# A change to a kernel

A Trainium2 kernel in raw Bass. Each change is traced through the code before it is run; then its result is given, and at the end why.

## The inputs

From the reference program:

~~~python
D_MODEL = 1024
BATCH = 1
SEQ = 256
DEPTH = 2
DEC_BATCH = 8
DEC_SEQ = 1
PAST_LEN = 2048
PAGE_SIZE = 128
F32 = jnp.float32
EPS = 1e-6
CHUNK = 128
N_EVEN = (DEPTH + 1) // 2
N_ODD = DEPTH // 2
D_FF = 2816
SSD_D_INNER = 2 * D_MODEL
SSD_HEAD_DIM = 64
SSD_HEADS = SSD_D_INNER // SSD_HEAD_DIM
SSD_GROUPS = 4
SSD_D_STATE = 128
SSD_CONV = 4
SSD_CONV_CH = SSD_D_INNER + 2 * SSD_GROUPS * SSD_D_STATE
RET_HEADS = 4
RET_QK = D_MODEL
RET_V = 2 * D_MODEL
RET_DK = RET_QK // RET_HEADS
RET_DV = RET_V // RET_HEADS
ROPE_BASE = 10000.0
AB_SIZES = (SSD_D_INNER, SSD_CONV_CH, SSD_HEADS, RET_QK, RET_QK, RET_V, RET_V)
IN_AB = sum(AB_SIZES)
M_HEADS = 4
M_QK = D_MODEL // 2
M_V = D_MODEL
M_DK = M_QK // M_HEADS
M_DV = M_V // M_HEADS
C_SIZES = (M_QK, M_QK, M_V, M_HEADS, M_HEADS, M_V)
IN_C = sum(C_SIZES)
MEM_LEN = 256
X_HEADS = 4
X_HEAD_DIM = D_MODEL // X_HEADS
kernel_name = 'hybrid_ssd_retention_mlstm_macaron_step'
~~~

The reference program's inputs, by name, type and shape:

~~~text
x_prompt: float32 [1, 256, 1024]
x_sample: float32 [8, 1, 1024]
cache_mem_k: float32 [2, 8, 256, 4, 256]
cache_mem_v: float32 [2, 8, 256, 4, 256]
state_conv: float32 [1, 8, 3, 3072]
state_ssm: float32 [1, 8, 32, 64, 128]
state_ret: float32 [1, 8, 4, 256, 512]
state_mlstm_c: float32 [1, 8, 4, 128, 256]
state_mlstm_n: float32 [1, 8, 4, 128]
state_mlstm_m: float32 [1, 8, 4]
mem_prompt: float32 [1, 256, 1024]
norm_ffn1: float32 [2, 1024]
w_ffn1_in: float32 [2, 1024, 5632]
w_ffn1_out: float32 [2, 2816, 1024]
norm_mix: float32 [2, 1024]
w_in_ab: float32 [1, 1024, 11296]
ssd_conv_w: float32 [1, 4, 3072]
ssd_conv_b: float32 [1, 3072]
ssd_dt_bias: float32 [1, 32]
ssd_a_log: float32 [1, 32]
ssd_d: float32 [1, 32]
ssd_norm: float32 [1, 2048]
w_out_ab: float32 [1, 4096, 1024]
w_in_c: float32 [1, 1024, 3080]
mlstm_i_bias: float32 [1, 4]
mlstm_f_bias: float32 [1, 4]
mlstm_norm: float32 [1, 1024]
w_out_c: float32 [1, 1024, 1024]
norm_xattn: float32 [2, 1024]
norm_mem: float32 [2, 1024]
w_xq: float32 [2, 1024, 1024]
w_xkv: float32 [2, 1024, 2048]
w_xo: float32 [2, 1024, 1024]
norm_ffn2: float32 [2, 1024]
w_ffn2_in: float32 [2, 1024, 5632]
w_ffn2_out: float32 [2, 2816, 1024]
norm_final: float32 [1024]
~~~

## The kernel

This version passes the check below. Parts that the changes do not touch are left out, as marked.

~~~python
from contextlib import ExitStack
import numpy as np
import concourse.bass as bass
from concourse import mybir
F32 = mybir.dt.float32
F32R = mybir.dt.float32r
ALU = mybir.AluOpType
ACT = mybir.ActivationFunctionType
AX = mybir.AxisListType.X
P = 128
D = 1024
KD = D // P
NP = 256
NS = 8
T = NP + NS
FF = 2816
KF = FF // P
# ... lines 18 to 22 left out
RH, RDK, RDV = 4, 256, 512
# ... lines 24 to 28 left out
def build(nc, A, O):
    with ExitStack() as ctx:
        sem_of = lambda name: ctx.enter_context(nc.semaphore(name))
        base = (nc.sbuf_base + 63) // 64 * 64
        top = [base]
        def place(name, shape, dt=F32, at=None):
# ... lines 35 to 46 left out
        ident = place("ident", [P, P])
        ones = place("ones", [P, P])
# ... lines 49 to 62 left out
        norm_at = top[0]
# ... lines 64 to 73 left out
        REG = top[0]
        psum = ctx.enter_context(nc.psum_tensor("psum", [P, 8, 512], F32))
        SSB = 4
        landed = [sem_of(f"landed{i}") for i in range(SLOTS)]
# ... lines 78 to 85 left out
        h_ready = sem_of("h_ready")
# ... lines 87 to 95 left out
        xss_done = sem_of("xss_done")
        xsd_done = sem_of("xsd_done")
# ... lines 98 to 103 left out
        stored = {"sp": sem_of("stored_sp"), "pool": sem_of("stored_pool")}
# ... lines 105 to 108 left out
        tot = dict(nx=0, xq=0, xacc=0, chunk=0, use=0, ffn=0, gate=0, stores=0, sq=0, grp=0, app=0, xt=0, tp=0)
# ... lines 110 to 116 left out
        stages = []
        class Stage:
            def sp(S, e): pass
            def pe(S, e): pass
            def act(S, e): pass
            def dve(S, e): pass
            def pool(S, e): pass
        def walk(eng, n, fn, last=0, first=0):
# ... lines 125 to 142 left out
        pending = []
        class Linear(Stage):
# ... lines 145 to 264 left out
            def act(S, e):
                S.both(e, Linear.split_hi, S.eact, "act")
# ... lines 267 to 272 stand in the diff
            def dve(S, e):
                S.base = count["lin"]
# ... lines 275 to 308 left out
        def residual(W, n, kt, tiles, parts, rhs, scale, gcol, ready=None, cpu=1, hooks=None, by_token=False, kwise=None, final=None, kready=None):
# ... lines 310 to 345 left out
            def pool(S, e):
# ... lines 347 to 352 stand in the diff
                    l = i * (4 // cpu) + u
                    par = (S.use0 + u) % 2
                    at = slice(0, 2) if tiles == 2 else slice(par, par + 1)
                    e.wait_ge(bank_free, i * (4 // cpu) + (S.use0 + u + 3))
                    e.wait_ge(acc_done, l + (a0 + 1))
                    xs = x[:, bass.ds(l * tiles, tiles), :]
# ... lines 359 to 365 stand in the diff
                e.tensor_scalar(dst[:, bass.ds(l * 2, 2), :], psum[:, 2 * par:2 * par + 2, 0:n], scale, None,
                                ALU.mult).then_inc(bank_free, 1)
            return dve
        rstd_two = rstd1[:, :, :].to_broadcast([P, 2, T])
        def scaled_out(dst, scale=1.0):
            def dve(e, l, par, use):
                e.scalar_tensor_tensor(out=dst[:, bass.ds(l * 2, 2), :], in0=psum[:, 2 * par:2 * par + 2, 0:T], scalar=scale, in1=rstd_two,
                                       op0=ALU.mult, op1=ALU.mult).then_inc(bank_free, 1)
# ... lines 374 to 454 left out
            def __init__(S):
                S.n, S.acc = tot["nx"], tot["xacc"]
                stages.append(S)
# ... lines 458 to 465 left out
            def act(S, e):
                e.wait_ge(xss_done, S.n)
                nc.scalar.activation(rstd1[:, 0, :], psum[:, 5, 0:T], ACT.Sqrt, scale=1.0 / D, bias=eps).then_inc(xsd_done, 1)
# ... lines 469 to 497 left out
            def act(S, e): S.run(e, 0)
            def dve(S, e): S.run(e, 1)
        def mv(e, par, out, src, scale=None):
# ... lines 501 to 638 left out
            def dve(S, e):
                e.wait_ge(tok, 6)
                link(e, "dve", e.tensor_copy(rstd1[:, 0, :], psum[:, SSB, 0:T]))
        class Gains(Stage):
            def __init__(S):
                S.t = turned()
                stages.append(S)
            def act(S, e):
                S.t(e)
            def dve(S, e):
                S.t(e)
        items = [([(p1[:, :], 112, P, 0)], lambda e, bank, par: mv(e, par, g1[:, 16:112], bank[:, 16:112])),
                 ([(p2[:, :], 120, P, 0)], lambda e, bank, par: mv(e, par, g2[:, :], bank[:, 0:120]))]
# ... lines 652 to 654 left out
        rows_turned, rows_hi, rows_lo = sem_of("rows_turned"), sem_of("rows_hi"), sem_of("rows_lo")
# ... lines 656 to 680 left out
        def spread72(e, out, b, rows):
            return e.matmul(out, sel[0:72, b:b + 1].to_broadcast([72, P]), rows, start=True, stop=True)
# ... lines 683 to 685 left out
        def ffn(layer, w_in, w_out, gcol, first=False, final=None, turns={}, side=({}, {})):
# ... lines 687 to 689 left out
            def act(e, l, par, use):
                e.wait_ge(gate_scaled, l + (q0 + 1))
                nc.scalar.activation(sg[:, par, :], sg[:, par, :], ACT.Silu).then_inc(gate_ready, 1)
# ... lines 693 to 706 left out
                def dve(S, e):
                    for q, n in kept:
                        e.wait_ge(q, n)
            stages.append(Wait())
            after_norm(w_in, KF, two_cols(w_in, 0, FF), stat=(lambda: stages.append(HeadRstd())) if first else None, act=act, dve=dve,
                       mid={1: [HeadSpread()]} if first else {}, hooks={2: gains_turn} if first else side[0])
            class HReady(Stage):
# ... lines 714 to 720 stand in the diff
            def start(n):
# ... lines 722 to 738 left out
        def all_of(*ws):
            return lambda e: [w(e) for w in ws] and None
        def at_least(s, n):
            return lambda e: e.wait_ge(s, n)
        SB = 5
        s_in = [sem_of(f"s_in{i}") for i in range(SB)]
# ... lines 745 to 754 stand in the diff
            R2 = R1 + 32 * T * 4
            xbc = place("xbc", [P, CT, T], at=R0)
# ... lines 757 to 795 left out
            conv_u = sem_of("conv_u")
            conv_own = sem_of("conv_own")
            conv_seq = sem_of("conv_seq")
# ... lines 799 to 832 left out
                def __init__(S, l):
                    S.l = l
# ... lines 835 to 839 left out
                def __init__(S, l):
                    S.l = l
# ... lines 842 to 882 left out
                def dve(S, e):
                    e.wait_ge(consts, CONSTS)
                    link(e, "dve", e.tensor_tensor(rot[:, :, :], rot[:, :, :], rstd1[:, :, :].to_broadcast([P, 4, T]), ALU.mult))
# ... lines 886 to 984 left out
            dte_ready = sem_of("dte_ready")
# ... lines 986 to 1020 left out
                def __init__(S, j4):
                    S.j4 = j4
# ... lines 1023 to 1056 left out
                def __init__(S, rest):
                    S.rest = rest
# ... lines 1059 to 1086 left out
                def pe(S, e):
                    ssd_sums(e, 0)
            TURNS = (0, 3, 2, 1)
            class SSDHeads(Stage):
                def __init__(S, s):
                    S.s = s
# ... lines 1093 to 1167 left out
                def dve(S, e):
                    for j in (14, 15):
                        ssd_out_pair(e, j)
# ... lines 1171 to 1176 left out
            qs = place("qs", [P, 8, NS], at=R2 + 37376)
            gs = place("gs", [P, 16, NS], at=R2 + 37760)
            ks = place("ks", [P, 8, NS], at=R2 + 38784)
# ... lines 1180 to 1190 stand in the diff
                items.append(([(vf[:, t + q // 2, (q % 2) * P:(q % 2 + 1) * P], P, P, (q % 2) * 256 + (q // 2) * P) for q in range(4)],
                              lambda e, bank, par, t=t: mv(e, par, v_tm[:, :, t * P:(t + 2) * P], bank.rearrange("p (b n) -> p b n", b=2))))
# ... lines 1193 to 1205 left out
            dec_done = sem_of("dec_done")
            bcb_done = sem_of("bcb_done")
            h_new = sem_of("h_new")
            hy_done = sem_of("hy_done")
            ssd_out = sem_of("ssd_out")
            qk_made = sem_of("ret_qk_made")
            st_view = lambda t, u: t[0, u // 2].rearrange("(j two) d n -> (two d) j n", two=2)[:, 8 * (u % 2):8 * (u % 2) + 8, :]
            class SampleStart(Stage):
                def dve(S, e):
# ... lines 1215 to 1223 stand in the diff
                def load(S, e, u):
                    e.dma_start(hb[:, u % 4, :, :], st_view(A["state_ssm"], u)).then_inc(hb_in[u % 4], 16)
                def pool(S, e):
                    u = S.u
                    if u == 0:
                        e.wait_ge(y_done, 32)
# ... lines 1230 to 1276 stand in the diff
                                               1.0, 0.0, ALU.mult, ALU.add, ysm[:, 8 * (u % 2) + j, b:b + 1]).then_inc(hy_done, 1)
# ... lines 1278 to 1288 stand in the diff
            ro_out = sem_of("ret_out_copied")
            rS_done = sem_of("ret_state_done")
# ... lines 1291 to 1293 left out
                def __init__(S, h, before):
                    S.h, S.before = h, before
# ... lines 1296 to 1311 left out
                def __init__(S, n):
                    S.n = n
# ... lines 1314 to 1328 left out
            class RetState(Stage):
                def __init__(S, i, before):
                    S.i, S.before = i, before
                def pe(S, e):
# ... lines 1333 to 1337 left out
                    m.then_inc(rS_done, 1)
                def act(S, e):
                    i = S.i
                    e.wait_ge(rS_done, i + 1)
                    if i >= 2:
                        e.wait_ge(rS_stored[i % 2], 16 * (i // 2))
# ... lines 1344 to 1350 stand in the diff
            s_new = sem_of("ret_s_new")
            s_used = sem_of("ret_s_used")
            qk_sum = sem_of("ret_qk_sum")
# ... lines 1354 to 1360 stand in the diff
            N_RET = NS * RH
            QC = 0
# ... lines 1363 to 1369 stand in the diff
                    e.wait_ge(rS_done, 2 * RH)
                    for i in range(SB - 1):
                        load_s(e, i)
                    e.wait_ge(ssd_out, 1)
                    load_s(e, SB - 1)
            class RetStart(Stage):
                def pe(S, e):
                    e.wait_ge(qk_made, 1)
                    e.wait_ge(hy_done, 8 * (2 * NS - 1))
                    for d in range(2):
                        m = e.matmul(psum[:, 5, QC:QC + 32], ones[:, :], qks[:, d:8:2, :], start=d == 0, stop=d == 1)
                    m.then_inc(qk_sum, 1)
                def dve(S, e):
# ... lines 1383 to 1392 stand in the diff
                e.tensor_copy(qm[:, h % 2, :, 0:64:9], qs[:, 2 * h:2 * h + 2, :]).then_inc(q_set, 1)
            class RetItem(Stage):
                def __init__(S, i):
                    S.i = i
                def pool(S, e):
                    j = S.i + SB
                    if j < N_RET:
                        e.wait_ge(s_used, S.i + 1)
                        load_s(e, j)
                def pe(S, e):
# ... lines 1403 to 1409 stand in the diff
                            e.wait_ge(rr_copied, h)
# ... lines 1411 to 1507 stand in the diff
            def gated_late(dst, stash, q0, final, ready=None):
# ... lines 1509 to 1528 left out
                    def dve(S, e):
                        mul(e, final - 1, (tot_use0 + final - 1) % 2)
                tot_use0 = tot["use"]
                return act, dve, Last()
            y_gated = sem_of("y_gated")
# ... lines 1534 to 1536 left out
            class SSDOut(Stage):
                def dve(S, e):
                    e.wait_ge(hy_done, 16 * NS)
# ... lines 1540 to 1550 stand in the diff
                      [RetValues(2), RetState(1, after_scores(1))],
# ... lines 1552 to 1571 left out
                def __init__(S, h):
                    S.h = h
# ... lines 1574 to 1583 left out
                def __init__(S):
                    S.grp = tot["grp"]
# ... lines 1586 to 1601 left out
                def act(S, e):
                    e.wait_ge(ret_tail, 2)
                    nc.scalar.activation(sqs, r8, ACT.Square).then_inc(ret_tail, 1)
            class RetSplit(Stage):
# ... lines 1606 to 1620 left out
                def act(S, e):
# ... lines 1622 to 1624 left out
                    nc.scalar.activation(rh_[:, :, NP:T], r8, ACT.Copy).then_inc(ret_tail, 1)
            t4 = lambda G: slice(4 * G, 4 * G + 4)
            def y_stat(G):
                first = lambda e, t: (e.wait_ge(ssd_out, 1), e.wait_ge(y_gated, 1), [e.wait_ge(q, 64) for q in rS_stored]) if t == 0 else None
                return behind(lambda: Stat(xbc[:, t4(G), :], 1, 4, rstd4[:, G:G + 1, :], first if G == 0 else None))
# ... lines 1630 to 1638 stand in the diff
            ret_at[1] = [SSDEnd(15), SSDOut()]
# ... lines 1640 to 1649 left out
                def pe(S, e):
                    e.wait_ge(hy_done, 16 * NS)
# ... lines 1652 to 1665 left out
            hook[7] = [g_last]
            Linear(W, 8, KD, 2, by_cols(W, 9248), (xnh, xnl), act=ag, dve=dg, late=True, mid={c: ret_at[2 * c] for c in range(8)}, ahead=ahead,
# ... lines 1668 to 1677 stand in the diff
                    v = dst[:, 0:16 * P].rearrange("p (k n) -> p k n", k=16)
                    src = Wo[half * 2048:(half + 1) * 2048, :].rearrange("(k p) n -> p k n", p=P)
# ... lines 1680 to 1693 left out
        X = {n: sem_of("x_" + n) for n in ("mem_in", "score", "nmax", "exp", "prob", "pv", "oh", "ol", "qb", "kused", "smax", "sexp", "sprob",
# ... lines 1695 to 1699 left out
        def cross_buffers():
            R = REG
# ... lines 1702 to 1727 left out
        def cross(layer):
            B = type("B", (), xbuf)
# ... lines 1730 to 1742 left out
                def dve(S, e):
                    for q, n in kept:
                        e.wait_ge(q, n)
# ... lines 1746 to 1774 left out
                def __init__(S, b):
                    S.b = b
                    S.bank = 4 + 2 * (b % 2)
# ... lines 1778 to 1847 left out
                def __init__(S, b):
                    S.b = b
# ... lines 1850 to 1865 left out
                def dve(S, e):
                    e.wait_ge(X["spv"], NS * (lc + 1))
                    e.tensor_copy(B.ost[0:104, :], psum[0:104, 4, 0:XD]).then_inc(X["ost"], 1)
# ... lines 1869 to 1883 left out
                def __init__(S, h):
                    S.h = h
# ... lines 1886 to 1908 left out
                def __init__(S, h0):
                    S.h0 = h0
# ... lines 1911 to 1922 left out
                def __init__(S, h):
                    S.h = h
# ... lines 1925 to 1944 left out
                        e.tensor_tensor(B.ol[:, i, 0:NP], psum[:, 6 + i % 2, 0:NP], B.oh[:, i, 0:NP].bitcast(F32), ALU.subtract).then_inc(X["ol"], 1)
# ... lines 1946 to 1965 left out
        def mixer_c():
            W = A["w_in_c"][0]
            R = REG
# ... lines 1969 to 2009 left out
            needs = lambda name, n: lambda e: need(e, name, n)
# ... lines 2011 to 2020 stand in the diff
            class Load(Stage):
# ... lines 2022 to 2062 left out
                    on(e.tensor_scalar(cols[0:4, 46:47], gr[:, 7, NP - 1:NP], -1.0, None, ALU.mult), "rows")
# ... lines 2064 to 2101 left out
                    on(e.tensor_tensor(qm[:, :, 0:64:9], q[:, :, NP:T], fib[:, :, 0:NS], ALU.mult), "qm")
            class Scores(Stage):
                def __init__(S, h):
                    S.h = h
# ... lines 2106 to 2143 left out
                def __init__(S, j):
                    S.j = j
# ... lines 2146 to 2197 left out
                def __init__(S, h):
                    S.h = h
# ... lines 2200 to 2238 left out
                def __init__(S, h, before):
                    S.h, S.before = h, before
# ... lines 2241 to 2267 left out
                def __init__(S, h, before):
                    S.h, S.before = h, before
# ... lines 2270 to 2291 left out
                def __init__(S, p):
                    S.p = p
# ... lines 2294 to 2311 left out
                def __init__(S, p, before=None):
                    S.p, S.before = p, before
# ... lines 2314 to 2400 left out
                def __init__(S, last):
                    S.t, S.n, S.gates = (slice(6, 8), 11, 4) if last else (slice(0, 6), 8, 3)
# ... lines 2403 to 2412 left out
                def __init__(S, wait):
                    S.wait = wait
                def pe(S, e):
                    S.wait(e)
# ... lines 2417 to 2492 left out
            def __init__(S, t):
                S.t = t
# ... lines 2495 to 2501 left out
            def act(S, e):
                nc.scalar.activation(cols[:, 58:59], ones[:, 0:1], ACT.Sqrt)
        class LastNorm(Stage):
            def __init__(S):
                S.n, S.acc, S.bank = tot["nx"], tot["xacc"], 2 * (tot["use"] % 2)
                stages.append(S)
# ... lines 2508 to 2526 left out
        class Final(Stage):
            def __init__(S):
                S.n, S.t0 = tot["nx"], tot["tp"]
                stages.append(S)
# ... lines 2531 to 2541 left out
            def sp(S, e):
                a, d = (S.t0 + 1) // 2, S.t0 // 2
                for half in range(2):
                    c = slice(half * 512, (half + 1) * 512)
                    e.wait_ge(tpa, a + half + 1)
                    store(e, "sp", O[0][0, 0:P, c], ytok[:, 0, c])
                    e.wait_ge(tpd, d + half + 1)
                    store(e, "sp", O[0][0, P:NP, c], ytok[:, 1, c])
# ... lines 2550 to 2567 stand in the diff
        block = ctx.enter_context(nc.Block())
# ... lines 2569 to 2592 left out
OUTS = [(1, NP, D), (NS, 1, D), (2, 1, MEM, XH, XD), (2, 1, MEM, XH, XD), (1, 1, 3, CONV_CH), (1, NS, 3, CONV_CH),
# ... lines 2594 to 2600 left out
    half = RDK // 2
# ... lines 2602 to 2609 left out
    end = np.stack([np.exp((NP - 1 - b * P - np.arange(P)) * g) for g in lg for b in range(2)], 1).astype(np.float32)
    return {"c_ident": np.eye(P, dtype=np.float32), "c_mask": mask, "c_rot": rot, "c_dtab": dtab, "c_tail": end}
def kernel(**inputs):
# ... lines 2613 to 2615 left out
    arrays, A = {}, {}
    for name, a in {**inputs, **constants()}.items():
        a = np.ascontiguousarray(a)
        arrays[f"in_{name}"] = a
        A[name] = nc.dram_tensor(f"in_{name}", a.shape, mybir.dt.from_np(a.dtype), kind="ExternalInput").ap()
    O = [nc.dram_tensor(f"out_{i}", shape, F32, kind="ExternalOutput").ap() for i, shape in enumerate(OUTS)]
# ... lines 2622 to 2624 left out
~~~

## The check

Each version is built for the chip and then run in the instruction-level simulator with its race detector on. The run must end, and the outputs must be finite and agree with the reference within bounds. A version can fail by a data race, a semaphore race, a deadlock, NaN or inf, wrong values, a read of memory that it has not written, or a refusal by the build. The simulator fills memory that was never written with NaN and refuses most reads of bytes that still belong to an earlier tile.

## Change 1, to the kernel above

~~~diff
--- before.py
+++ after.py
@@ -267,6 +267,8 @@
             def pool(S, e):
                 if S.epool:
                     S.epool(S, e)
+                    if S.cpu == 2:
+                        return
                 for l in range(S.n):
                     S.hook("pool", e, 0, l, S.mid)
                     S.hook("pool", e, 0, l)
@@ -347,6 +349,8 @@
                 e.wait_ge(bank_free, u0 + 2)
                 e.memset(acc[:, :, :], 0.0).then_inc(acc_done, 1)
                 def add(i, r):
+                    if cpu == 2:
+                        S.hook("pool", e, i, r)
                     if r % cpu != cpu - 1:
                         return
                     u = r // cpu
@@ -359,7 +363,7 @@
                     e.tensor_tensor(sq[:, at, :], xs, xs, ALU.mult).then_inc(xs_ready, 1)
                     e.wait_ge(xs_ready, l + (q0 + 1))
                     e.tensor_tensor(acc[:, at, :], acc[:, at, :], sq[:, at, :], ALU.add).then_inc(acc_done, 1)
-                walk(e, S.n, add)
+                walk(e, S.n, add, first=max([0] + [l + 1 for l in S.hooks]) if cpu == 2 else 0)
             return Linear(W, n, kt, tiles, parts, rhs, ready=ready, act=act, dve=dve, cpu=cpu, pool=pool, hooks=hooks, straight=True, kwise=kwise, kready=kready)
         def copy_out(dst, scale=1.0, n=T):
             def dve(e, l, par, use):
@@ -714,7 +718,7 @@
                 def pe(S, e):
                     e.wait_ge(h_ready, f0 + KF + 2)
             residual(w_out, 2 * KD, KF // 2, 1, by_rows(w_out, KF // 2), (Hh, Hl), 0.5, gcol,
-                     ready=at_least(h_ready, f0 + KF // 2 + 2), cpu=2, hooks={0: [HReady()] + side[1].get(0, []), **{c: w for c, w in side[1].items() if c}, **turns}, by_token=True, final=final)
+                     ready=at_least(h_ready, f0 + KF // 2 + 2), cpu=2, hooks={c: ([HReady()] if c == 0 else []) + side[1].get(c, []) + turns.get(c, []) for c in {0, *side[1], *turns}}, by_token=True, final=final)
         G_FFN1, G_MIX, G_X, G_MEM, G_FFN2, G_FIN, G_SSD, G_M = 0, 16, 32, 48, 64, 80, 88, 104
         def gated(dst, func):
             q0 = tot["gate"]
@@ -745,10 +749,13 @@
         s_out = [sem_of(f"s_out{i}") for i in range(SB)]
         s_buf = lambda i: i % SB
         ret_moves = [16 * len([i for i in range(NS * RH) if s_buf(i) == k]) for k in range(SB)]
-        LB = 8
+        LB, AHEAD = 6, 3
+        KEEP = REG + 80128
+        LATE = [16 * len([n for n in range(16) if n % LB == k]) for k in range(LB)]
         steps_over = []
         hb_moves = []
         deferred = []
+        ring_at = []
         def mixer_ab():
             W = A["w_in_ab"][0]
             R0, R1 = REG, REG + CT * T * 4
@@ -1180,11 +1187,18 @@
             qks = place("qks", [P, 8, NS], at=R2 + 39040)
             qkb = place("qkb", [P, RH, NS], at=R2 + 39296)
             k_tm = place("k_tm", [P, 2, 1024], at=R0 + 16 * T * 4)
-            BC = place("BC", [72, 2, 512], F32R, at=norm_at)
+            BC = place("BC", [72, 512], F32R, at=norm_at)
+            deck = place("deck", [P, 16, NS], at=norm_at + 3200)
+            bcp = place("bcp", [P, 4, NS], at=norm_at + 3712)
+            bcs = place("bcs", [P, 4, NS], at=norm_at + 3840)
+            bcol = place("bcol", [P, 4, NS], at=R2 + 39424)
+            keep_x = place("keep_x", [P, 16, NS], at=KEEP)
+            keep_d = place("keep_d", [P, 16, NS], at=KEEP + 512)
+            keep_b = place("keep_b", [P, 64 + 32], at=KEEP + 1024)
             jk = place("jk", [P, 4, P], at=norm_at + 4096)
             ysm = place("ysm", [P, 16, NS], at=norm_at + 6144)
             rst = place("rst", [P, 2, 512], at=tab_at)
-            bc_rows = Rows72(xbc[:, 16:24, :], BC.rearrange("p q n -> p (q n)"), 8, 4, all_of(qkv_out, at_least(y_out_, 16)))
+            bc_rows = Rows72(xbc[:, 20:24, :], BC, 4, 5, all_of(qkv_out, at_least(y_out_, 16)))
             bc_rows_ready = tot["rows"]
             items = []
             for t in range(0, 16, 2):
@@ -1215,9 +1229,20 @@
                     e.wait_ge(dte_ready, 1)
                     e.wait_ge(xbc_ready, 13)
                     link(e, "dve", e.tensor_tensor(xdt[:, :, :], xbc[:, 0:16, NP:T], dtE[:, :, 0:NS], ALU.mult))
+                    e.tensor_copy(deck[:, :, :], dtE[:, :, NS:2 * NS])
+                    e.tensor_copy(bcol[:, :, :], xbc[:, 16:20, NP:T])
+                    e.tensor_tensor(bcp[:, :, :], xbc[:, 16:20, NP:T], xbc[:, 20:24, NP:T], ALU.mult)
                     e.tensor_copy(qs[:, :, :], qf[:, :, NP:T])
                     e.tensor_copy(ks[:, :, :], kf[:, :, NP:T])
                     e.tensor_tensor(qks[:, :, :], qf[:, :, NP:T], kf[:, :, NP:T], ALU.mult).then_inc(qk_made, 1)
+            class SampleSums(Stage):
+                def pe(S, e):
+                    e.wait_ge(qk_made, 1)
+                    e.matmul(psum[:, 4, 0:32], ones[:, :], bcp[:, :, :].rearrange("p g b -> p (g b)"), start=True, stop=True).then_inc(qk_sum, 1)
+            class SampleSumsOut(Stage):
+                def dve(S, e):
+                    e.wait_ge(qk_sum, 1)
+                    e.tensor_copy(bcs[:, :, :], psum[:, 4, 0:32].rearrange("p (g b) -> p g b", g=4)).then_inc(qk_made, 1)
             class SSDSample(Stage):
                 def __init__(S, u):
                     S.u = u
@@ -1230,47 +1255,27 @@
                         for i in range(4):
                             S.load(e, i)
                     if 1 <= u < 2 * NS - 3:
-                        e.wait_ge(hb_out[(u - 1) % 4], 16 * ((u - 1) // 4 + 1))
                         e.wait_ge(hy_done, 8 * u)
                         S.load(e, u + 3)
-                def act(S, e):
-                    u, b = S.u, S.u // 2
-                    if u == 0:
-                        e.wait_ge(dte_ready, 1)
-                    if u >= 2:
-                        S.keep(e, u - 2)
-                    e.wait_ge(hb_in[u % 4], 16 * (u // 4 + 1))
-                    for j in range(8):
-                        v = hb[:, u % 4, j, :]
-                        jj = 8 * (u % 2) + j
-                        ins = nc.scalar.activation(v, v, ACT.Copy, scale=dtE[:, jj, NS + b:NS + b + 1])
-                    ins.then_inc(dec_done, 1)
-                def keep(S, e, u):
-                    e.wait_ge(h_new, u + 1)
-                    e.dma_start(st_view(O[7], u), hb[:, u % 4, :, :]).then_inc(hb_out[u % 4], 16)
                 def pe(S, e):
                     u = S.u
                     if u == 0:
                         e.wait_ge(rows_lo, bc_rows_ready)
+                    if u == 1:
+                        e.wait_ge(qk_made, 2)
                     if u >= 2:
                         e.wait_ge(hy_done, 8 * (u - 1))
                     c = 256 * (u % 2)
-                    spread72(e, psum[:, 5 - u % 2, :].rearrange("p (q n) -> p q n", q=2), u // 2, BC[:, :, c:c + 256]).then_inc(bcb_done, 1)
+                    spread72(e, psum[:, 5 - u % 2, 0:256], u // 2, BC[:, c:c + 256]).then_inc(bcb_done, 1)
                 def dve(S, e):
                     if S.u >= 1:
-                        S.update(e, S.u - 1)
-                def update(S, e, u):
+                        S.read(e, S.u - 1)
+                def read(S, e, u):
                     b = u // 2
                     e.wait_ge(bcb_done, u + 1)
-                    e.wait_ge(dec_done, u + 1)
+                    e.wait_ge(hb_in[u % 4], 16 * (u // 4 + 1))
                     for j in range(8):
-                        v, n = hb[:, u % 4, j, :], (j // 4) * P
-                        ins = e.scalar_tensor_tensor(out=v, in0=psum[:, 5 - u % 2, n:n + P], scalar=xdt[:, 8 * (u % 2) + j, b:b + 1],
-                                                     in1=v, op0=ALU.mult, op1=ALU.add)
-                    ins.then_inc(h_new, 1)
-                    e.wait_ge(h_new, u + 1)
-                    for j in range(8):
-                        n, c = 8 * u + j, 256 + (j // 4) * P
+                        n, c = 8 * u + j, (j // 4) * P
                         if n >= 4:
                             e.wait_ge(hy_done, n - 3)
                         e.tensor_tensor_reduce(jk[:, j % 4, :], hb[:, u % 4, j, :], psum[:, 5 - u % 2, c:c + P],
@@ -1278,11 +1283,8 @@
             class SSDEnd(SSDSample):
                 def pool(S, e): pass
                 def pe(S, e): pass
-                def act(S, e):
-                    S.keep(e, 2 * NS - 2)
-                    S.keep(e, 2 * NS - 1)
-                def dve(S, e):
-                    S.update(e, 2 * NS - 1)
+                def dve(S, e):
+                    S.read(e, 2 * NS - 1)
             rs_done = sem_of("ret_scores")
             ra_ready = sem_of("ret_att")
             ro_done = sem_of("ret_out_done")
@@ -1344,7 +1346,7 @@
                     nc.scalar.activation(rst[:, i % 2, :], psum[:, 6, :], ACT.Copy).then_inc(rS_out, 1)
                     e.wait_ge(rS_out, i + 1)
                     e.dma_start(O[8][0, 0, i // 2, (i % 2) * P:(i % 2 + 1) * P, :], rst[:, i % 2, :]).then_inc(rS_stored[i % 2], 16)
-            sb = place("sb", [P, SB, 2, 512], at=R2 + 16896)
+            sb = [place(f"sb{i}", [P, 2, 512], at=R0 + 16 * T * 4 + 4096 if i == 1 else R2 + 16896 + 4096 * i) for i in range(SB)]
             buf = s_buf
             sdec = sem_of("ret_decayed")
             vb_done = sem_of("ret_vb")
@@ -1354,7 +1356,7 @@
             rr_turned = sem_of("ret_rows_turned")
             q_set, rr_copied, ret_tail = sem_of("ret_q_set"), sem_of("ret_rows_copied"), sem_of("ret_tail")
             qm = place("qm", [P, 2, 2, 64], at=rstdm_at)
-            rrow = place("rrow", [P, RH, 512], at=R0 + 16 * T * 4)
+            rrow = place("rrow", [P, RH, 256], at=R0 + 16 * T * 4)
             gam = [1.0 - 2.0 ** (-5 - h) for h in range(RH)]
             item = lambda i: (i % NS, i // NS)
             sv = lambda t, i: t[0, i % NS, i // NS].rearrange("(two p) n -> p two n", two=2)
@@ -1363,7 +1365,7 @@
             lane = lambda d, half: slice(32 * (2 * d + half), 32 * (2 * d + half) + NS)
             part_of = lambda h: slice((h % 2) * 256, (h % 2) * 256 + 256)
             def load_s(e, i):
-                e.dma_start(sb[:, buf(i), :, :], sv(A["state_ret"], i)).then_inc(s_in[buf(i)], 16)
+                e.dma_start(sb[buf(i)][:, :, :], sv(A["state_ret"], i)).then_inc(s_in[buf(i)], 16)
             class RetLoad(Stage):
                 def pool(S, e):
                     e.wait_ge(ro_done, 2 * RH)
@@ -1383,10 +1385,10 @@
                     link(e, "dve", e.memset(qm[:, :, :, :], 0.0))
                     for h in range(2):
                         set_q(e, h)
-                    e.wait_ge(qk_sum, 1)
+                    e.wait_ge(qk_sum, 2)
                     link(e, "dve", e.tensor_copy(qkb[:, :, :], psum[:, 5, QC:QC + 32].rearrange("p (h b) -> p h b", h=RH)))
                     e.memset(psum[:, 5, :], 0.0).then_inc(qk_made, 1)
-                    e.wait_ge(qk_made, 2)
+                    e.wait_ge(qk_made, 3)
                     v = vf[:, :, NP:T].rearrange("p (h t) b -> p h t b", h=RH)
                     e.tensor_tensor(v, v, qkb[:, :, :].unsqueeze(2).to_broadcast([P, RH, 4, NS]), ALU.mult)
             def set_q(e, h):
@@ -1403,7 +1405,7 @@
                     i = S.i
                     b, h = item(i)
                     if i == 0:
-                        e.wait_ge(qk_made, 2)
+                        e.wait_ge(qk_made, 3)
                     if b == 0:
                         e.wait_ge(q_set, h + 1)
                         if h >= 1:
@@ -1411,97 +1413,159 @@
                     e.wait_ge(s_in[buf(i)], 16 * (i // SB + 1))
                     for d in range(2):
                         for half in range(2):
-                            m = e.matmul(psum[lane(d, half), 5, part_of(h)], qm[:, h % 2, d, b * NS:(b + 1) * NS], sb[:, buf(i), d, half * 256:half * 256 + 256],
+                            m = e.matmul(psum[lane(d, half), 5, part_of(h)], qm[:, h % 2, d, b * NS:(b + 1) * NS], sb[buf(i)][:, d, half * 256:half * 256 + 256],
                                          start=b == 0, stop=b == NS - 1)
                     m.then_inc(s_used, 1)
             keep_v = place("keep_v", [P, 64 + 128], at=norm_at + 2 * T * 4)
             keep_k = place("keep_k", [P, 8, NS], at=norm_at + 2 * T * 4 + 768)
-            later = place("later", [P, LB, 2, 512], at=REG + 57344)
-            late_in, late_out = s_in[0:4] + hb_in, s_out[0:4] + hb_out
-            late_base = ret_moves[0:4] + [64] * 4
-            late_out_base = [0] * 4 + [64] * 4
-            v_late = place("v_late", [72, 2048], F32R, at=REG + 49152)
+            ring = s_in + hb_in[0:1], s_out + hb_out[0:1]
+            late_decayed, late_spread, late_updated = conv_u, conv_own, conv_seq
+            B_late = place("B_late", [72, 512], F32R, at=REG + 49152)
+            v_late = [place("v_late0", [72, 1024], F32R, at=REG + 51200), place("v_late1", [72, 1024], F32R, at=REG + 67232)]
+            late_bufs = [[place(f"late{q}_{k}", [P, 1024], at=at + 4096 * k) for k in range(LB)] for q, at in enumerate((REG + 55296, REG + 71328))]
             class RetKeep(Stage):
                 def dve(S, e):
                     e.memset(keep_v[:, 0:64], 0.0)
                     e.tensor_copy(keep_v[:, 64:192].rearrange("p (t b) -> p t b", b=NS), vf[:, :, NP:T])
                     link(e, "dve", e.tensor_copy(keep_k[:, :, :], ks[:, :, :]))
-            class LateRows(Rows72):
-                def __init__(S, ready):
-                    S.dst, S.n, S.bank0, S.ready = v_late, 4, 6, ready
+            class LateRow(Rows72):
+                def __init__(S, src, dst, bank, ready=None):
+                    S.src, S.dst, S.bank0, S.ready, S.n = src, dst, bank, ready, 1
                     S.r0 = tot["rows"]
-                    tot["rows"] += S.n
-                def pe(S, e):
-                    S.ready(e)
-                    for j in range(S.n):
-                        if j >= 2:
-                            e.wait_ge(rows_lo, S.r0 + j - 1)
-                        for q in range(4):
-                            t = 4 * j + q
-                            e.transpose(psum[0:72, S.bank0 + j % 2, q * P:(q + 1) * P], keep_v[:, 8 * t:8 * t + 72], ident[:, :])
-                            m = e.transpose(psum[0:NS, S.bank0 + j % 2, q * P:(q + 1) * P], keep_v[:, 64 + 8 * t:72 + 8 * t], ident[:, :])
-                        m.then_inc(rows_turned, 1)
-            def load_late(e, i):
-                e.dma_start(later[:, i % LB, :, :], sv(A["state_ret"], i)).then_inc(late_in[i % LB], 16)
-            class RetLater(Stage):
-                def __init__(S, free, rows):
-                    S.free, S.rows = free, rows
+                    tot["rows"] += 1
+                def pe(S, e):
+                    if S.ready:
+                        S.ready(e)
+                    for q in range(4):
+                        e.transpose(psum[0:72, S.bank0, q * P:(q + 1) * P], S.src[:, 8 * q:8 * q + 72], ident[:, :])
+                        m = e.transpose(psum[0:NS, S.bank0, q * P:(q + 1) * P], S.src[:, 64 + 8 * q:72 + 8 * q], ident[:, :])
+                    m.then_inc(rows_turned, 1)
+            class Later(Stage):
+                def __init__(S, n, view, src, dst, bufs, base_in, base_out, rows):
+                    S.n, S.view, S.src, S.dst, S.bufs, S.base_in, S.base_out, S.rows = n, view, src, dst, bufs, base_in, base_out, rows
+                def load(S, e, n):
+                    k = n % LB
+                    out = S.base_out[k] + 16 * (n // LB)
+                    if out:
+                        e.wait_ge(ring[1][k], out)
+                    e.dma_start(S.view(S.bufs[k]), S.src(n)).then_inc(ring[0][k], 16)
+                def landed(S, e, n):
+                    e.wait_ge(ring[0][n % LB], S.base_in[n % LB] + 16 * (n // LB + 1))
+                def keep(S, e, n):
+                    e.dma_start(S.dst(n), S.view(S.bufs[n % LB])).then_inc(ring[1][n % LB], 16)
+            class LaterStart(Stage):
+                def __init__(S, job, free):
+                    S.job, S.free = job, free
                 def pool(S, e):
                     S.free(e)
-                    for i in range(LB):
-                        load_late(e, i)
-                def pe(S, e):
-                    e.wait_ge(rows_lo, S.rows.r0 + S.rows.n)
+                    for n in range(AHEAD):
+                        S.job.load(e, n)
+            class SSDUpdate(Stage):
+                def __init__(S, job, n):
+                    S.job, S.n = job, n
+                def pool(S, e):
+                    if S.n + AHEAD < 16:
+                        e.wait_ge(bcb_done, 2 * NS + S.n + 1)
+                        S.job.load(e, S.n + AHEAD)
+                def pe(S, e):
+                    n = S.n
+                    if n == 0:
+                        e.wait_ge(rows_lo, S.job.rows[0].r0 + 1)
+                    if n >= 2:
+                        e.wait_ge(h_new, n - 1)
+                    spread72(e, psum[:, 6 + n % 2, 0:256], n // 2, B_late[:, 256 * (n % 2):256 * (n % 2) + 256]).then_inc(bcb_done, 1)
+                def keep(S, e, n):
+                    e.wait_ge(h_new, n + 1)
+                    S.job.keep(e, n)
+                def act(S, e):
+                    n = S.n
+                    if n >= 1:
+                        S.keep(e, n - 1)
+                    S.job.landed(e, n)
+                    for j in range(8):
+                        v = S.job.bufs[n % LB][:, j * P:(j + 1) * P]
+                        ins = nc.scalar.activation(v, v, ACT.Copy, scale=keep_d[:, 8 * (n % 2) + j, n // 2:n // 2 + 1])
+                    ins.then_inc(dec_done, 1)
+                def dve(S, e):
+                    n = S.n
+                    e.wait_ge(dec_done, n + 1)
+                    e.wait_ge(bcb_done, 2 * NS + n + 1)
+                    for j in range(8):
+                        v, c = S.job.bufs[n % LB][:, j * P:(j + 1) * P], (j // 4) * P
+                        ins = e.scalar_tensor_tensor(out=v, in0=psum[:, 6 + n % 2, c:c + P], scalar=keep_x[:, 8 * (n % 2) + j, n // 2:n // 2 + 1],
+                                                     in1=v, op0=ALU.mult, op1=ALU.add)
+                    ins.then_inc(h_new, 1)
+            class SSDStored(SSDUpdate):
+                def pool(S, e): pass
+                def pe(S, e):
+                    e.wait_ge(h_new, 2 * NS)
+                def dve(S, e): pass
+                def act(S, e):
+                    S.keep(e, 2 * NS - 1)
             class RetUpdate(Stage):
-                def __init__(S, i):
-                    S.i = i
+                def __init__(S, job, n, i, banks):
+                    S.job, S.n, S.i, S.banks = job, n, i, banks
                 def pool(S, e):
-                    i = S.i - 2
-                    if 0 <= i < N_RET - LB:
-                        e.wait_ge(late_out[i % LB], late_out_base[i % LB] + 16 * (i // LB + 1))
-                        load_late(e, i + LB)
-                def pe(S, e):
-                    i = S.i
+                    if S.n + AHEAD < 16:
+                        e.wait_ge(late_spread, 12 + S.i + 1)
+                        S.job.load(e, S.n + AHEAD)
+                def pe(S, e):
+                    n, i = S.n, S.i
                     b, h = item(i)
-                    if i >= 2:
-                        e.wait_ge(s_new, i - 1)
-                    spread72(e, psum[:, 6 + i % 2, :], b, v_late[:, h * 512:(h + 1) * 512]).then_inc(vb_done, 1)
-                def keep(S, e, i):
-                    e.wait_ge(s_new, i + 1)
-                    e.dma_start(sv(O[9], i), later[:, i % LB, :, :]).then_inc(late_out[i % LB], 16)
-                def act(S, e):
-                    i = S.i
-                    if i >= 1:
-                        S.keep(e, i - 1)
-                    e.wait_ge(late_in[i % LB], late_base[i % LB] + 16 * (i // LB + 1))
-                    v = later[:, i % LB, :, :]
-                    nc.scalar.activation(v, v, ACT.Copy, scale=gam[item(i)[1]]).then_inc(sdec, 1)
-                    if i == N_RET - 1:
-                        S.keep(e, i)
-                def dve(S, e):
-                    i = S.i
+                    if n % NS == 0:
+                        e.wait_ge(rows_lo, S.job.rows[n // NS].r0 + 1)
+                    if n >= 2:
+                        e.wait_ge(late_updated, 72 + i - 1)
+                    spread72(e, psum[:, S.banks[n % 2], :], b, v_late[i // 16][:, (h % 2) * 512:(h % 2 + 1) * 512]).then_inc(late_spread, 1)
+                def keep(S, e, n, i):
+                    e.wait_ge(late_updated, 72 + i + 1)
+                    S.job.keep(e, n)
+                def act(S, e):
+                    n, i = S.n, S.i
+                    if n >= 1:
+                        S.keep(e, n - 1, i - 1)
+                    S.job.landed(e, n)
+                    v = S.job.bufs[n % LB][:, :]
+                    nc.scalar.activation(v, v, ACT.Copy, scale=gam[item(i)[1]]).then_inc(late_decayed, 1)
+                def dve(S, e):
+                    n, i = S.n, S.i
                     b, h = item(i)
-                    e.wait_ge(sdec, i + 1)
-                    e.wait_ge(vb_done, i + 1)
+                    e.wait_ge(late_decayed, 12 + i + 1)
+                    e.wait_ge(late_spread, 12 + i + 1)
                     for d in range(2):
-                        v = later[:, i % LB, d, :]
-                        ins = e.scalar_tensor_tensor(out=v, in0=psum[:, 6 + i % 2, :], scalar=keep_k[:, 2 * h + d, b:b + 1], in1=v,
+                        v = S.job.bufs[n % LB][:, d * 512:(d + 1) * 512]
+                        ins = e.scalar_tensor_tensor(out=v, in0=psum[:, S.banks[n % 2], :], scalar=keep_k[:, 2 * h + d, b:b + 1], in1=v,
                                                      op0=ALU.mult, op1=ALU.add)
-                    ins.then_inc(s_new, 1)
-            def late_work(free):
-                rows = LateRows(free)
-                items = [RetUpdate(i) for i in range(N_RET)]
-                first = [rows, RetLater(free, rows)]
-                half = N_RET // 2
-                spots = list(range(1, 22, 2)), list(range(1, 16, 3))
-                at = [{}, {}, {}, {}]
-                for n, it in enumerate(items):
-                    f, m = n // half, n % half
-                    j, c = (0, spots[0][m]) if m < len(spots[0]) else (1, spots[1][m - len(spots[0])])
-                    at[2 * f + j].setdefault(c, []).append(it)
-                at[0].setdefault(0, []).extend(first)
-                return at
-            deferred.append(late_work)
+                    ins.then_inc(late_updated, 1)
+            class RetStored(RetUpdate):
+                def pool(S, e): pass
+                def pe(S, e):
+                    e.wait_ge(late_updated, 72 + S.i + 1)
+                def dve(S, e): pass
+                def act(S, e):
+                    S.keep(e, S.n, S.i)
+            def placed(rows, start, items, end, at_in, at_out):
+                hooks = {}, {}
+                hooks[0][0] = [start, rows[0]]
+                if len(rows) > 1:
+                    hooks[0].setdefault(1, []).append(rows[1])
+                for it, (f, c) in zip(items, [(0, c) for c in at_in] + [(1, c) for c in at_out]):
+                    hooks[f].setdefault(c, []).append(it)
+                hooks[1].setdefault(at_out[-1] + 1, []).append(end)
+                return hooks
+            def late_ssm(free):
+                rows = [LateRow(keep_b, B_late, 4, free)]
+                job = Later(16, lambda t: t.rearrange("p (j n) -> p j n", j=8), lambda n: st_view(A["state_ssm"], n), lambda n: st_view(O[7], n),
+                            late_bufs[0], ret_moves + [64], [0] * LB, rows)
+                return placed(rows, LaterStart(job, free), [SSDUpdate(job, n) for n in range(16)], SSDStored(job, 15), range(2, 22, 2), (0, 2, 4, 6, 8, 10))
+            def late_ret(q, free, base_in, base_out):
+                rows = [LateRow(keep_v[:, 32 * (2 * q + j):], v_late[q][:, j * 512:(j + 1) * 512], (4, 5 + q)[j], free) for j in range(2)]
+                job = Later(16, lambda t: t.rearrange("p (d n) -> p d n", d=2), lambda n: sv(A["state_ret"], 16 * q + n), lambda n: sv(O[9], 16 * q + n),
+                            late_bufs[q], base_in, base_out, rows)
+                banks = ((6, 7), (5, 7))[q]
+                return placed(rows, LaterStart(job, free), [RetUpdate(job, n, 16 * q + n, banks) for n in range(16)], RetStored(job, 15, 16 * q + 15, banks),
+                              range(2, 22, 2) if q == 0 else [*range(2, 22, 2), 21], (0, 2, 4, 6, 8, 10) if q == 0 else (1, 3, 5, 7, 9))
+            deferred.extend((late_ssm, late_ret, at_least(h_new, 2 * NS), ring))
             yh = place("yh", [P, 16, T], F32R, at=R1)
             yl = place("yl", [P, 16, T], F32R, at=R0)
             y = xbc[:, 0:16, :]
@@ -1540,11 +1604,21 @@
                     e.wait_ge(gate_ready, qz + 8)
                     v = xbc[:, 0:16, NP:T]
                     link(e, "dve", e.tensor_tensor(v, v, dcol[:, :].unsqueeze(2).to_broadcast([P, 16, NS]), ALU.mult))
+                    e.wait_ge(ro_done, 2 * RH)
+                    e.wait_ge(rS_done, 2 * RH)
+                    e.memset(keep_b[:, 0:64], 0.0)
+                    e.tensor_copy(keep_b[:, 64:96].rearrange("p (g b) -> p g b", g=4), bcol[:, :, :])
+                    e.tensor_copy(keep_d[:, :, :], deck[:, :, :])
+                    link(e, "dve", e.tensor_copy(keep_x[:, :, :], xdt[:, :, :]))
+                    w = xdt.rearrange("p (g j) b -> p g j b", g=4)
+                    link(e, "dve", e.tensor_tensor(ysm[:, :, :], ysm[:, :, :], deck[:, :, :], ALU.mult))
+                    link(e, "dve", e.tensor_tensor(w, w, bcs[:, :, :].unsqueeze(2).to_broadcast([P, 4, 4, NS]), ALU.mult))
+                    link(e, "dve", e.tensor_tensor(ysm[:, :, :], ysm[:, :, :], xdt[:, :, :], ALU.add))
                     link(e, "dve", e.tensor_tensor(v, v, ysm[:, :, :], ALU.add))
                     e.tensor_tensor(v, v, zs[:, :, :], ALU.mult).then_inc(ssd_out, 1)
             after_state = lambda i: at_least(rS_out, i + 1)
             after_scores = lambda h: at_least(ra_ready, h + 1)
-            points = [[bc_rows, SampleStart()] + v_turn, v_turn2, k_turn,
+            points = [[bc_rows, SampleStart(), SampleSums()] + v_turn, [SampleSumsOut()] + v_turn2, k_turn,
                       [RetScores(0, vt_ready)],
                       [RetValues(0), RetState(0, after_scores(0))],
                       [RetValues(1), RetScores(1, after_state(0))],
@@ -1630,9 +1704,9 @@
             def y_apply(G):
                 return behind(lambda: Apply(xbc[:, t4(G), :], 1, 4, rstd4[:, G:G + 1, :], G_SSD + 4 * G, yh[:, t4(G), :], yl[:, t4(G), :]))
             def r_stat(G):
-                return behind(lambda: Stat(vf[:, t4(G), :], 1, 4, rstd_r[:, G:G + 1, :], lambda e, t: e.wait_ge(ro_out, 2 * G + 2) if t == 0 else None, n=NP))
+                return behind(lambda: Stat(vf[:, t4(G), :], 1, 4, rstd_r[:, G:G + 1, :], lambda e, t: (e.wait_ge(ro_out, 2 * G + 2), e.wait_ge(hy_done, 16 * NS)) if t == 0 else None, n=NP))
             def r_apply(G):
-                stored_h = (lambda e: [e.wait_ge(q, 64) for q in hb_out] and None) if G == 0 else None
+                stored_h = at_least(hy_done, 16 * NS) if G == 0 else None
                 return behind(lambda: Apply(vf[:, t4(G), :], 1, 4, rstd_r[:, G:G + 1, :], None, rh_[:, t4(G), :], rl_[:, t4(G), :], n=NP, wait=stored_h))
             ret_at = [[] for _ in range(33)]
             ret_at[0] = [SSDSample(15)]
@@ -1668,10 +1742,10 @@
                    hooks={c: ret_at[2 * c + 1] + hook[c] for c in range(8)})
             steps_over.extend([(cb_done, 4), (cb_ready, 4), (bc_done, 32), (bc_free, 32), (e_diag, 16), (e_done, 32), (att_ready, 32),
                                (y_done, 32), (y_out_, 16), (dte_done, 1), (dte_ready, 1), (xw_ready, 16), (st_done, 16), (st_out, 4),
-                               (dec_done, 2 * NS), (bcb_done, 2 * NS), (h_new, 2 * NS), (hy_done, 16 * NS), (ssd_out, 1), (rs_done, RH),
+                               (dec_done, 2 * NS), (bcb_done, 4 * NS), (h_new, 2 * NS), (hy_done, 16 * NS), (ssd_out, 1), (rs_done, RH),
                                (ra_ready, RH), (ro_done, 2 * RH), (ro_out, 2 * RH), (rS_done, 2 * RH), (rS_out, 2 * RH),
-                               (sdec, NS * RH), (vb_done, NS * RH), (s_new, NS * RH), (s_used, NS * RH), (rr_copied, RH), (q_set, RH),
-                               (qk_made, 2), (qk_sum, 1), (y_gated, 2)])
+                               (sdec, 0), (vb_done, 0), (s_new, 0), (s_used, NS * RH), (rr_copied, RH), (q_set, RH),
+                               (qk_made, 3), (qk_sum, 2), (y_gated, 2)])
             Wo = A["w_out_ab"][0]
             def one_half(half):
                 def parts(dst, i, r):
@@ -2011,10 +2085,11 @@
             region_free = evicted()
             cin = [s for s in s_in] + hb_moves[0]
             cout = [s for s in s_out] + hb_moves[1]
-            base = [n + 64 for n in ret_moves[0:4]] + ret_moves[4:] + [128] * 4
-            base_out = [64] * 4 + [0] + [128] * 4
+            base = [n + 2 * m for n, m in zip(ret_moves + [64], LATE)] + [64] * 3
+            base_out = [2 * m for m in LATE] + [0] * 3
             PAIRS = MH * NS // 2
             moved = [16 * len([p for p in range(PAIRS) if p % NB == j]) for j in range(NB)]
+            ring_at.extend(([n + m for n, m in zip(base, moved)], [n + m for n, m in zip(base_out, moved)]))
             cview = lambda t, p: t[0, 2 * (p % 4):2 * (p % 4) + 2, p // 4].rearrange("b d e -> d b e")
             def load_c(e, p):
                 e.dma_start(cb[:, p % NB, :, :], cview(A["state_mlstm_c"], p)).then_inc(cin[p % NB], 16)
@@ -2550,18 +2625,22 @@
                 e.wait_ge(tpa, a + 3)
                 e.wait_ge(tpd, d + 3)
                 store(e, "sp", O[1].rearrange("b o d -> (b o) d"), ystok[:, :])
-        side = [({}, {}), ({}, {})]
+        class LateStored(Stage):
+            def sp(S, e):
+                for q, n, m in zip(deferred[3][1], ring_at[1], LATE):
+                    e.wait_ge(q, n + m)
+        def over(layer):
+            return all_of(*[at_least(q, n) for q, n in pending], at_least(X["sol"], layer + 1), at_least(X["ol"], 8 * layer + 8))
         for layer in range(2):
             last = layer == 1
-            ffn(layer, A["w_ffn1_in"][layer], A["w_ffn1_out"][layer], G_MIX + 8 * layer, first=layer == 0, side=side[1])
+            side = deferred[1](0, deferred[2], [n + m for n, m in zip(ret_moves + [64], LATE)], LATE) if last else ({}, {})
+            ffn(layer, A["w_ffn1_in"][layer], A["w_ffn1_out"][layer], G_MIX + 8 * layer, first=layer == 0, side=side)
             (mixer_ab if layer == 0 else mixer_c)()
             cross(layer)
-            if not last:
-                work = deferred[0](all_of(*[at_least(q, n) for q, n in pending], at_least(X["sol"], 1), at_least(X["ol"], 8)))
-                side = [(work[0], work[1]), (work[2], work[3])]
-            ffn(layer, A["w_ffn2_in"][layer], A["w_ffn2_out"][layer], None if last else G_FFN1 + 8, final=scale_y if last else None,
-                side=({}, {}) if last else side[0],
+            side = deferred[1](1, over(layer), *ring_at) if last else deferred[0](over(layer))
+            ffn(layer, A["w_ffn2_in"][layer], A["w_ffn2_out"][layer], None if last else G_FFN1 + 8, final=scale_y if last else None, side=side,
                 turns={2 * t + 3: [TurnY(t)] + ([RootTable()] if t == 5 else []) for t in range(KD - 1)} if last else {})
+        stages.append(LateStored())
         stages.append(TurnY(KD - 1))
         LastNorm()
         Final()
~~~

### Trace

1. Hunks in order.
- `Linear.pool`: returns after `epool` when `cpu == 2`.
- `residual.pool`: runs hooks inside `add` and passes `first=` to `walk`.
- FFN: merges `side` and `turns` lists per chunk.
- Constants: `LB` 8 to 6, `AHEAD`, `KEEP`, `LATE`, `ring_at`.
- Decode buffers: `BC` halved; `deck`, `bcp`, `bcs`, `bcol`, `keep_x/d/b` added; `bc_rows` moves to bank 5.
- `SampleSums` uses bank 4, `qk_sum`, `qk_made`.
- `SSDSample` loses its state update and store, keeps a read.
- `sb` becomes five tiles; `rrow` is halved.
- `qk_made`/`qk_sum` thresholds rise by one.
- Late jobs are rewritten over `ring`, `conv_u`, `conv_own`, `conv_seq`, banks 4 to 7.
- `SSDOut` corrects `ysm` and saves operands.
- `r_stat`/`r_apply` wait on `hy_done`.
- `steps_over`, mixer_c bases, the driver loop and `LateStored` follow.

2. Pool hooks. The residual has `S.n` = 2*KD = 16. For the SSD job the last hook is chunk 11, so `first` = 12; with turns (3..15) it is 16. `S.hook("pool", e, i, r)` precedes the `r % cpu` return, so even chunks are not skipped. Could pool block a PE it waits on? At residual chunk 0 pool waits `bcb_done` 16+10+1, raised by PE's hook at that chunk. PE there depends on `h_new` 9, from a load issued at FFN-in hooks. No cycle appears. `walk`'s rounding is left out.

3. Decode mathematics. New state is d*h + x*B, so the output is d*(C·h) + x*(B·C). `read` forms C·h into `ysm`; `SSDOut` multiplies by `deck`, multiplies `xdt` by `bcs` through `(g j)` with 4 tiles per group, and adds. `bcp` is B times C per state partition, and the `ones` matmul spreads the sum to all 128 partitions. `keep_x` is copied under `link` before `xdt` is overwritten. The values agree.

4. Bank 4 and `qk_made`. `SampleStart` raises `qk_made` to 1 after `bcp`; PE waits 1, writes bank 4, `qk_sum` 1; DVE copies, `qk_made` 2. Sample 0 spreads in bank 5 after `rows_lo`; sample 1 spreads in bank 4 after `e.wait_ge(qk_made, 2)`. `RetStart` then takes `qk_sum` to 2 and `qk_made` to 3, and both waiters ask for exactly that. Its bank 5 write waits `hy_done` 120, which covers sample 14, the last in bank 5. Banks used by `v_turn` are left out.

5. Does `k_turn` overwrite `xbc[:, 16:24]` while DVE still reads B and C? `k_tm` starts at R0+16*T*4, exactly where that range starts. PE waits `qk_made` 1 in `SampleSums` before it reaches the turns, and the copies into `k_tm` need those transposes. The Trainium skill's PSUM page gives VectorE a strict FIFO queue, so the final increment follows the reads. Closed.

6. `hb` recycling. At u=1 pool waits `hy_done` 8 and loads 4 into slot 0, read by sample 0; at u=12 it waits 96 and loads 15 into slot 3, read by sample 11. Each slot gets four loads, total 64. `read` waits 16*(u//4+1) for its slot. The removed `hb_out` waits guarded stores that no longer exist. Closed.

7. Addresses. `norm_at`: `BC` 0..2048, `keep_v` 2112..2880, `keep_k` ..3136, `deck` 3200..3712, `bcp` ..3840, `bcs` ..3968, `jk` at 4096, `ysm` at 6144. Disjoint. R2 = REG+59136, so `KEEP` = R2+20992, exactly the former `sb` slot 1. That slot now sits at REG+20992..25088, in the second half of dead `k_tm`, past `rrow`'s 4096 bytes; `RetLoad` waits `rS_done` 8. `SSDOut` waits `ro_done` 8 and `rS_done` 8 before filling `KEEP`. `bcol` ends at R2+39552.

8. `rrow` with 256 columns: each of four lanes holds 256 columns per head, so the payload fits. The indexing lines are left out; an access by `part_of(h)` on the odd heads would go past the end. Unresolved, no printed line shows it.

9. Ring counts. `ret_moves` is 112,112,96,96,96; plus `hb_in[0]` 64. `LATE` for 16 items over 6 slots is 48,48,48,48,32,32. SSD starts at those bases with store base 0; ret 0 adds one `LATE`; mixer_c adds two; ret 1 adds `moved`; `LateStored` adds the last. Slot 5 in `cin` is `hb_in[0]`, as in `ring`. Loads: n=0..2 at start; the hook of n loads n+3; load 6 waits store 0 at 16; load 15 waits slot 3 at 32. Consistent.

10. Step counters. `bcb_done` is 16 after the mixer, and late waits 16+n+1, ending at 32 = 4*NS. `dec_done` and `h_new` now start at 0 and end at 16. `qk_made` 3, `qk_sum` 2. The offsets 12, 12 and 72 rest on the convolution totals, whose lines are left out; the 12 fits 24 tiles in pairs.

11. Late rows. `keep_v[:, 32*jj:]` with 8*q reaches 96+24+72 = 192, its width; `keep_b` reaches 24+72 = 96. The updates wait `rows_lo`: item 8 waits row 1. Placement gives 10+6 and 11+5 = 16 items. The act store of n-1 waits DVE's update n-1, and PE's bank reuse waits update n-2. `late0` ends at REG+79872, below `KEEP`; `late1` covers `KEEP` only after its use.

12. Bank 5 in ret 0: `LateRow` j=1 writes it at chunk 1, while the norm's `ACT.Sqrt` reads `psum[:, 5, 0:T]`. Is that read ordered? Its wait is only `h_new` 16. PE's chunk 0 precedes it on the queue, and `Linear.act` runs `split_hi` through `S.both`; if PE waits on a split issued after the Sqrt, ACT's FIFO orders it. Those waits are left out, so this stays open rather than shown. For ret 1 the first bank 5 spread waits `rows_lo`, which follows row 0's conversion.

13. Persistence. `keep_v` and `keep_k` must now live through mixer_c, and `KEEP` through `cross(0)`. The overlays there are left out; the printed names place nothing on those bytes. `r_stat` waiting on `hy_done` 128 needs `SSDEnd` ahead of it; its placement is left out.

14. Forecast: no printed line produces a fault; counts, banks and bytes agree throughout. The riskiest new access is the reuse of `xbc[:, 16:24]` under `k_tm`, closed by `e.wait_ge(qk_made, 1)` in `SampleSums`. The leading residual risk is an unordered access, bank 5 at ret 0 or an overlay in left-out lines. A pass is the likelier result.

Verdict before the run: it passes the check (chance of passing: 66 in 100).

### Result

The version failed with a data race.

~~~text
PsumBankConflict: PSUM bank conflict (core 0): PE WRITE(psum) and the earlier Activation READ(psum) both use PSUM bank 5, partitions 0-31, and nothing orders them: the earlier instruction is Activation instruction #768 and engine PE is only synchronized with Activation instructions through #766.
Prior Instruction I-14746 : ACT Activation wait:S[xss_done]>=4 out=[dt.float32@rstd1_72_set:[[264, 128], [1, 264]]] in=[dt.float32@psum_set+2560:[[4096, 128], [1, 264]], dt.float32@cols_63_set+61:[[64, 128], [1, 1]], 0.0009765625, 0] func=ActivationFunctionType.Sqrt  update:S[xsd_done]++1
Current Instruction I-7727 :  PE Matmult wait:S[h_new]>=16 out=[dt.float32@psum_set+2560:[[4096, 72], [1, 128]]] in=[dt.float32@ident_55_set:[[128, 128], [1, 128]], dt.float32@keep_v_139_set+32:[[192, 128], [1, 72]]] start_tensor_calc=True stop_tensor_calc=True is_transpose=True tile_size=(128, 128) tile_position=(0, 0) 
~~~

## Trying a fix

Step 12 left this open. PE's transpose of `keep_v` from column 32, waiting only `h_new` 16, is ret 0's second `LateRow`; the Sqrt waiting `xss_done` 4 reads bank 5. A repair must supply a free bank: 6, with spreads held until both rows are split, also guarding ret 1.

~~~diff
--- before.py
+++ after.py
@@ -1514,5 +1514,5 @@
                     b, h = item(i)
                     if n % NS == 0:
-                        e.wait_ge(rows_lo, S.job.rows[n // NS].r0 + 1)
+                        e.wait_ge(rows_lo, S.job.rows[-1].r0 + 1)
                     if n >= 2:
                         e.wait_ge(late_updated, 72 + i - 1)
@@ -1560,5 +1560,5 @@
                 return placed(rows, LaterStart(job, free), [SSDUpdate(job, n) for n in range(16)], SSDStored(job, 15), range(2, 22, 2), (0, 2, 4, 6, 8, 10))
             def late_ret(q, free, base_in, base_out):
-                rows = [LateRow(keep_v[:, 32 * (2 * q + j):], v_late[q][:, j * 512:(j + 1) * 512], (4, 5 + q)[j], free) for j in range(2)]
+                rows = [LateRow(keep_v[:, 32 * (2 * q + j):], v_late[q][:, j * 512:(j + 1) * 512], (4, 6)[j], free) for j in range(2)]
                 job = Later(16, lambda t: t.rearrange("p (d n) -> p d n", d=2), lambda n: sv(A["state_ret"], 16 * q + n), lambda n: sv(O[9], 16 * q + n),
                             late_bufs[q], base_in, base_out, rows)
~~~

Row 1 leaves bank 5 to the Sqrt; `h_new` 16 already covers the last reads of bank 6 by the SSD updates. The first spread into bank 6, at chunk 2, now waits until row 1 from chunk 1 is split, so no circular wait appears. The counts stay. The remaining risk lies later: ret 1, the left-out convolution totals behind 12 and 72, and overlays in `mixer_c`. A pass is more likely than not. Chance of passing: 66 in 100.

The patched version failed with a data race.

~~~text
RaceCondition: Single-core race (core 0)
READ(late1_3_153) without proper synchronization with prior op WRITE(late1_3_153) which is Activation instruction #1160, but this READ is only synchronized with Activation instructions through #1157. The current op is SDMA packets on HWDGE queue of Activation (qActDynamicHW) engines 0,1,2,3,4,5,6,7,8,9,10,11,12,13,14,15 (#82 on engine 0).
Prior Instruction I-15571 : ACT Activation wait:S[s_in3]>=272 out=[dt.float32@late1_3_153_set:[[1024, 128], [1, 1024]]] in=[dt.float32@late1_3_153_set:[[1024, 128], [1, 1024]], 0, 0.99609375, 0] func=ActivationFunctionType.Copy  update:S[conv_u]++1
[cut]
~~~

### A second try, on top of the first

The bank 5 fault is gone and another, which it hid, now shows. The message, cut at its end, has an Activation-queue DMA reading `late1_3` ordered only through Activation #1157, while decay #1160 wrote it. Scale 0.99609375 is head 3; `s_in3` 272 likely makes it item 15, stored by `RetStored`. An exact `late_updated` wait would order the store behind the DVE update, hence behind its decay. So the 72 in the change likely understates `conv_seq`'s total, set in left-out lines; other waits likely hid this elsewhere. A repair can count updates from a sound base. Decay and update can alternate on `conv_u`, whose base 12 the DVE waits already exercised: item i ends at 12+2i+2, and the next decay follows that wait. All four uses of `late_updated` are mended.

~~~diff
--- before.py
+++ after.py
@@ -1420,5 +1420,5 @@
             keep_k = place("keep_k", [P, 8, NS], at=norm_at + 2 * T * 4 + 768)
             ring = s_in + hb_in[0:1], s_out + hb_out[0:1]
-            late_decayed, late_spread, late_updated = conv_u, conv_own, conv_seq
+            late_decayed, late_spread = conv_u, conv_own
             B_late = place("B_late", [72, 512], F32R, at=REG + 49152)
             v_late = [place("v_late0", [72, 1024], F32R, at=REG + 51200), place("v_late1", [72, 1024], F32R, at=REG + 67232)]
@@ -1516,8 +1516,8 @@
                         e.wait_ge(rows_lo, S.job.rows[-1].r0 + 1)
                     if n >= 2:
-                        e.wait_ge(late_updated, 72 + i - 1)
+                        e.wait_ge(late_decayed, 12 + 2 * i - 2)
                     spread72(e, psum[:, S.banks[n % 2], :], b, v_late[i // 16][:, (h % 2) * 512:(h % 2 + 1) * 512]).then_inc(late_spread, 1)
                 def keep(S, e, n, i):
-                    e.wait_ge(late_updated, 72 + i + 1)
+                    e.wait_ge(late_decayed, 12 + 2 * i + 2)
                     S.job.keep(e, n)
                 def act(S, e):
@@ -1531,5 +1531,5 @@
                     n, i = S.n, S.i
                     b, h = item(i)
-                    e.wait_ge(late_decayed, 12 + i + 1)
+                    e.wait_ge(late_decayed, 12 + 2 * i + 1)
                     e.wait_ge(late_spread, 12 + i + 1)
                     for d in range(2):
@@ -1537,9 +1537,9 @@
                         ins = e.scalar_tensor_tensor(out=v, in0=psum[:, S.banks[n % 2], :], scalar=keep_k[:, 2 * h + d, b:b + 1], in1=v,
                                                      op0=ALU.mult, op1=ALU.add)
-                    ins.then_inc(late_updated, 1)
+                    ins.then_inc(late_decayed, 1)
             class RetStored(RetUpdate):
                 def pool(S, e): pass
                 def pe(S, e):
-                    e.wait_ge(late_updated, 72 + S.i + 1)
+                    e.wait_ge(late_decayed, 12 + 2 * S.i + 2)
                 def dve(S, e): pass
                 def act(S, e):
~~~

ACT issues decay i only after its wait for update i-1, and `RetStored` links ret 0 to ret 1, so the increments form one chain and each wait names one of them. Stores, bank reuse and the final PE wait become exact. The patch rests on `conv_u` ending at 12; a larger total would bring the race back, a smaller one a deadlock. Since the fault came at the last store, little later work remains to fail. Chance of passing: 66 in 100.

The patched version passed the check.

The run confirms that both reported races are gone and that base 12 for `conv_u` serves; the patched version was not run on a chip. That `conv_seq` stood above 72 remains a guess at left-out lines, and so does "the fault came at the last store". The patch cures. The first try's "A repair must supply a free bank" was too strict: a wait that puts the Sqrt before the transpose would also meet the rule (not run). Nor did ret 1 need a guard: its row 1 already used bank 6, and its spreads use banks 5 and 7. The new wait still makes the first spread of ret 1, into bank 5, wait for row 1. `late_spread`'s base 12 was not tested alone.

## Why change 1 failed

The deciding rule, in the message and on the Trainium skill's PSUM page, is that two engines on one bank and quadrant must be ordered. The replaced `LateRows` used banks 6 and 7, clear of the norm's bank.

If the guess about `conv_seq` holds, the second fault's rule is this: a count on a reused semaphore starts at the total it already holds, or a wait can pass on an earlier item's increment. Before the change the stores counted on `s_new`, from zero.

A chip would be harmed if the Sqrt and the transpose overlap: `PSUM_COLLISION` and wrong reads. The transpose in the message, landing first, would also overwrite the sums in columns 0 to 127 of partitions 0 to 71 before the Sqrt reads them (not run).

The trace in hindsight. Step 12 reached the exact pair and asked the right question, then left it open on a guess: "if PE waits on a split issued after the Sqrt". The printed `scaled_out` points the other way: rstd multiplies the finished PSUM result there, so a linear of that kind needs the Sqrt neither for the split nor for its first chunks' matmuls. Step 14 then wrote that "counts, banks and bytes agree throughout", against the open step 12.

Step 10 let the offsets "rest on the convolution totals, whose lines are left out", and found a fit for the 12 alone. The second run points at the 72, though the true total is not printed. In the ret jobs, step 11's statement that the bank reuse waits for update n-2 rests on the same base, and so does the order of the store in the second message after its own update. The patched version counts both on `conv_u` instead.

To carry over. When a change moves a PE write into another PSUM bank, list the reads and writes of other engines in that bank and quadrant, and find what orders each of them before or after the write. Where a norm's rstd is applied only at evacuation, early matmuls need not provide that order. When a change reuses a semaphore, establish the total it already holds before adding to it.
